# A change to a kernel

A Trainium2 kernel in raw Bass. Each change is traced through the code before it is run; then its result is given, and at the end why.

## The inputs

From the reference program:

~~~python
D_MODEL = 1024
BATCH = 1
SEQ = 512
DEPTH = 2
CTX_LEN = 256
GRID_W = 64
MIX_WIDTH = D_MODEL
GLA_HEADS = 4
GLA_DV = MIX_WIDTH // 2 // GLA_HEADS
GLA_DK = GLA_DV // 2
GLA_RANK = 16
GLA_TAU = 16.0
GLA_CHUNK = 64
GLA_K_W = GLA_HEADS * GLA_DK
GLA_V_W = GLA_HEADS * GLA_DV
FOURIER_GROUPS = 4
FOURIER_WIDTH = MIX_WIDTH // 4
CONV_GROUPS = 4
CONV_WIDTH = MIX_WIDTH - GLA_V_W - FOURIER_WIDTH
CONV_K = 3
FFN_HIDDEN = -(-8 * D_MODEL // (3 * 256)) * 256
RMS_EPS = 1e-6
N_MOD = 6
STATE_COLS = GLA_K_W + GLA_V_W + 2 * GLA_RANK
IN_COLS = STATE_COLS + GLA_K_W + GLA_V_W + FOURIER_WIDTH + 3 * CONV_WIDTH
STATE_SPLITS = [GLA_K_W, GLA_K_W + GLA_V_W, GLA_K_W + GLA_V_W + GLA_RANK]
kernel_name = "hybrid_gla_fourier_conv_dit_block"
_drawn_inputs = setup_inputs
def setup_inputs(seed: int = 0) -> dict:
    key = jax.random.key(seed)
    ks = jax.random.split(key, 24)
    f32 = jnp.float32
    D = D_MODEL
    def nrm(k, shape, scale):
        return jax.random.normal(k, shape, f32) * scale
    def gain(k, shape):
        return 1.0 + 0.05 * jax.random.normal(k, shape, f32)
    return {
        "x": nrm(ks[0], (BATCH, SEQ, D), 1.0),
        "c": nrm(ks[1], (BATCH, D), 1.0),
        "ctx": nrm(ks[2], (BATCH, CTX_LEN, D), 1.0),
        "c_ctx": nrm(ks[3], (D,), 1.0),
        "w_mod": nrm(ks[4], (DEPTH, D, N_MOD * D), 0.5 * D ** -0.5),
        "b_mod": nrm(ks[5], (DEPTH, N_MOD * D), 0.02),
        "g_mix_pre": gain(ks[6], (DEPTH, D)),
        "g_mix_post": gain(ks[7], (DEPTH, D)),
        "g_ffn_pre": gain(ks[8], (DEPTH, D)),
        "g_ffn_post": gain(ks[9], (DEPTH, D)),
        "w_in": nrm(ks[10], (DEPTH, D, IN_COLS), D ** -0.5),
        "w_dec_f": nrm(ks[11], (DEPTH, GLA_RANK, GLA_K_W), GLA_RANK ** -0.5),
        "b_dec_f": nrm(ks[12], (DEPTH, GLA_K_W), 0.1),
        "w_dec_b": nrm(ks[13], (DEPTH, GLA_RANK, GLA_K_W), GLA_RANK ** -0.5),
        "b_dec_b": nrm(ks[14], (DEPTH, GLA_K_W), 0.1),
        "gla_norm_w": gain(ks[15], (DEPTH, GLA_V_W)),
        "conv_w": nrm(ks[16], (DEPTH, CONV_K, CONV_WIDTH), CONV_K ** -0.5),
        "conv_b": nrm(ks[17], (DEPTH, CONV_WIDTH), 0.02),
        "w_out": nrm(ks[18], (DEPTH, MIX_WIDTH, D), MIX_WIDTH ** -0.5),
        "w_ffn_in": nrm(ks[19], (DEPTH, D, 2 * FFN_HIDDEN), D ** -0.5),
        "w_ffn_out": nrm(ks[20], (DEPTH, FFN_HIDDEN, D), FFN_HIDDEN ** -0.5),
    }
def setup_inputs(seed=0):
    import zlib
    import numpy as np
    out = dict(_drawn_inputs(seed))
    spreads = {}
    factors = {'ctx': 2.79,
     'c_ctx': 4.06,
     'g_mix_post': 3.214,
     'g_ffn_post': 3.18,
     'b_dec_f': 4.914,
     'b_dec_b': 4.862,
     'gla_norm_w': 5.357,
     'conv_b': 8.0}
    for name, (base, spread) in spreads.items():
        noise = np.random.default_rng([zlib.crc32(name.encode()), seed]).standard_normal(out[name].shape)
        drawn = base * np.exp(spread * noise) if base else spread * noise
        out[name] = __import__('jax').numpy.asarray(drawn.astype(out[name].dtype))
    for name, factor in factors.items():
        out[name] = (out[name] * factor).astype(out[name].dtype)
    return out
~~~

## The kernel

This version passes the check below. Parts that the changes do not touch are left out, as marked.

~~~python
import itertools
from contextlib import ExitStack
import numpy as np
import concourse.bass as bass
from concourse import mybir
from concourse.alu_op_type import AluOpType as ALU
F32 = mybir.dt.float32
F32R = mybir.dt.float32r
I32 = mybir.dt.int32
ACT = mybir.ActivationFunctionType
P = 128
DEPTH, D, SEQ, CTX = 2, 1024, 512, 256
TOK = SEQ + CTX
KT = D // P
# ... lines 15 to 17 left out
BLOCKS = (8, 8, 6)
# ... lines 19 to 33 left out
MOD_UNIT = {(0, 0): "G0", (0, 1): "N0", (0, 2): "N0", (1, 0): "G0", (1, 1): "G0", (1, 2): "G0"}
X_PIECES = 2
PB, PG, PCW, PCB, PGN, PCOLS = 0, 48, 80, 86, 88, 92
# ... lines 37 to 42 stand in the diff
    return range(max(first, FAST), first + BLOCKS[b])
def normal_pairs(L, b):
    first = sum(BLOCKS[:b])
    return range(first, min(first + BLOCKS[b], FAST) if L == 0 else first + BLOCKS[b])
def tiles_of(L):
    return (4, 5, 0, 1, 2, 3) if L == 0 else (0, 1, 2, 3)
def build_order():
    modk = lambda L, g, ks: order.extend(("modk", L, g, k) for k in ks)
    order = [("pos", 0)]
# ... lines 52 to 78 left out
            steps("res", 0, (0, 1))
# ... lines 80 to 87 left out
                    steps("res", 0, (2 * i + 2, 2 * i + 3))
# ... lines 89 to 94 left out
            steps("nrm", 0, range(3))
# ... lines 96 to 99 left out
            steps("nrm", 0, range(3, KT))
# ... lines 101 to 105 left out
            steps("res", 1, range(KT))
# ... lines 107 to 111 left out
            steps("nrm", 1, range(KT))
# ... lines 113 to 117 left out
            steps("res", 0, range(KT))
# ... lines 119 to 125 left out
                steps("nrm", 0, range(KT))
# ... lines 127 to 129 left out
    for L in range(DEPTH):
# ... lines 131 to 176 left out
        order.append(("msq", L, tiles[-1]))
        if L == 1:
# ... lines 179 to 186 stand in the diff
                order.append(("ffn_in", L, b, first))
            if L == 0:
# ... lines 189 to 193 left out
ORDER = build_order()
def chunks_of(e):
    kind, L = e[0], e[1]
# ... lines 197 to 213 left out
def tokens(L, name=None):
    return TOK if L == 0 or name in STATE_NAMES else SEQ
def segments(T):
    return [(0, SEQ, 0)] + ([(SEQ, TOK, 1)] if T > SEQ else [])
# ... lines 218 to 225 left out
class Plan:
    def __init__(self):
        self.n0, self.full, self.before, self.acc = {}, {}, {}, {}
        n, used, kinds, copies, acc = 0, dict.fromkeys(("A0", "A1", "N0", "N1", "G0", "G1"), 0), {}, {}, 0
        g = 0
        for e in ORDER:
# ... lines 232 to 234 left out
            units = []
            if kind == "modk" and e[3] == 0:
                units = [MOD_UNIT[e[1:3]]]
# ... lines 238 to 259 left out
            elif kind == "o":
                units = [f"A{self.tile_turn(L, e[2])}"]
            elif kind == "wout":
                units = []
# ... lines 264 to 276 left out
            elif kind == "late":
                units = [f"A{e[3] % 2}"]
            elif kind == "mean" or kind == "sq" and e[4] == 0:
                units = [f"N{e[3]}"]
# ... lines 281 to 293 left out
PLAN = Plan()
PIECES = [e for e in ORDER if e[0] == "modk"]
PIECE = {e: i for i, e in enumerate(PIECES)}
MTURN = {e: i + 1 for i, e in enumerate(x for x in ORDER if x[0] == "mturn")}
LOW_V = (0, 3, 5, 7)
SQ, NRM, RES = ({e: i + 1 for i, e in enumerate(x for x in ORDER if x[0] == kind)} for kind in ("sq", "nrm", "res"))
YN = {e: i + 1 for i, e in enumerate(x for x in ORDER if x[0] == "res" and x[1] == 1 and x[4] % 2)}
RSTD = {e: i + 1 for i, e in enumerate(x for x in ORDER if x[0] in ("mean", "rstd"))}
LOWS = {e: i + 1 for own in (True, False)
# ... lines 303 to 305 left out
HALF_SEQ, HALF_CTX = SEQ // 2 + 2, CTX // 2 + 2
# ... lines 307 to 311 left out
X_BACK = {(0, 0): 32, (0, 1): 64, (1, 0): 96}
CHUNKS = [c for e in ORDER for c in chunks_of(e)]
# ... lines 314 to 319 stand in the diff
    return PLAN.n0[PIECES[p - 2]] + RAW + RING - 1
def bass_hybrid_block(nc: bass.Bass, stream, pairs, modw, xT, pos_row, pos_col, cols, wdec, masks, mats, wide, x_keep, out):
    with ExitStack() as ctx:
        def sb(name, shape, dt=F32, stack=None):
            return (stack or ctx).enter_context(nc.sbuf_tensor(name, shape, dt))
        def sem(name):
            return ctx.enter_context(nc.semaphore(name))
        first = ExitStack()
        with first:
            raw0 = sb("raw0", [P, KT - 2, MW], stack=first)
        h_hi = sb("h_hi", [P, KT, TOK], F32R)
        h_lo = sb("h_lo", [P, KT, TOK], F32R)
        raw = sb("raw", [P, RAW, 1024])
        w_hi = sb("w_hi", [P, RING, 1024], F32R)
# ... lines 334 to 340 stand in the diff
        mat = sb("mat", [P, 4 * P + 2 * P + 2])
        chan = sb("chan", [P, 2 * P])
# ... lines 343 to 353 left out
        coef = sb("coef", [P, DEPTH, 6, KT, 2])
# ... lines 355 to 390 left out
            S = sb("S", [P, 2, 12, 2, DV], stack=mix)
# ... lines 392 to 410 left out
        A = [ps("A0", 1024), ps("A1", 1024)]
        N = ps("N", 1024)
        G = [ps("G0", 512), ps("G1", 512)]
        first_in = [sem(f"first_in{j}") for j in range(KT - 2)]
        mod_in, mod_used = [sem(f"mod_in{j}") for j in range(2)], sem("mod_used")
        raw_in = [sem(f"raw_in{j}") for j in range(RAW)]
        hi_done, lo_done, chunk_used = sem("hi_done"), sem("lo_done"), sem("chunk_used")
        free = {u: sem(f"free_{u}") for u in ("A0", "A1", "N0", "N1", "G0", "G1")}
# ... lines 419 to 422 left out
        x_kept, x_back, out_sent = sem("x_kept"), sem("x_back"), sem("out_sent")
# ... lines 424 to 428 left out
        conv_f, conv_hi, conv_ready = sem("conv_f"), sem("conv_hi"), sem("conv_ready")
        qk_ready = sem("qk_ready")
        osq_ready, orstd_ready, yg_ready, yhi_ready, ylo_ready = (
            sem("osq_ready"), sem("orstd_ready"), sem("yg_ready"), sem("yhi_ready"), sem("ylo_ready"))
        ssq_ready, rstd_ready, xnew_ready, sq_ready, sq_used = (
            sem("ssq_ready"), sem("rstd_ready"), sem("xnew_ready"), sem("sq_ready"), sem("sq_used"))
        haff_ready, hhi_ready = sem("haff_ready"), sem("hhi_ready")
# ... lines 436 to 445 stand in the diff
        def col(L, at, n=1):
            return par[:, L * PCOLS + at:L * PCOLS + at + n]
        def turn(L, tt):
            return tiles_of(L).index(tt) % 2
# ... lines 450 to 473 left out
        def halves_of(L, ch):
            for t0, n, at in ((0, SEQ, 0), (SEQ, CTX, HALF_SEQ))[:1 if L else 2]:
                yield fy[:, ch, t0:t0 + n // 2 + 1], A[ch][:, at:at + n // 2 + 1]
                yield fy[:, ch, t0 + n - 1:t0 + n // 2:-1], A[ch][:, 512 + at + 1:512 + at + n // 2]
        def chunk_kind(n):
            return CHUNKS[n][0]
        def y_all(h, tt):
# ... lines 481 to 487 stand in the diff
        T_hi, T_lo = {1: t1_hi, 2: t2_hi, 3: t3_hi, 4: t4_hi}, {1: t1_lo, 2: t2_lo, 3: t3_lo, 4: t4_lo}
        T_f = {1: quarter(t1_f[:, :, :].rearrange("p a b -> p (a b)")), 2: quarter(x_flat[:, H4:2 * H4]),
               3: quarter(x_flat[:, 3 * H4:4 * H4]), 4: quarter(m_flat[:, H4:2 * H4])}
        def y_block(k2, t2):
            return y[:, 4 * k2:4 * k2 + 4, HALF * t2:HALF * t2 + HALF]
        def h_block(k2, t2):
            return [t[:, 4 * k2:4 * k2 + 4, HALF * t2:HALF * t2 + HALF] for t in (h_hi, h_lo)]
        def t_block(j):
            return [t[j] for t in (T_hi, T_lo)]
# ... lines 497 to 513 stand in the diff
            return 5 * q + READ_DVE.index(pos) + 1
        part, up = mrow[:, 0:HALF], ssq[:, 0:TOK]
        lo_half, hi_half = slice(0, HALF), slice(HALF, TOK)
        block = ctx.enter_context(nc.Block())
        @block.sync
        def _(sp):
            sp.dma_start(par[:, :], cols).then_inc(par_in, 16)
            sp.dma_start(one_d[:, :], wide[:, 256:384]).then_inc(one_in, 16)
            def piece(p):
                if p >= KT:
                    sp.wait_ge(mod_used, p - 1 if p >= KT + 2 else p - KT + 1)
                sp.dma_start(piece_at(p), modw[p]).then_inc(first_in[p - 2] if 2 <= p < KT else mod_in[p % 2], 16)
            sp.dma_start(posr[:, :, :], pos_row).then_inc(x_in, 16)
            sp.dma_start(posc[:, :, :], pos_col).then_inc(x_in, 16)
            sp.dma_start(x[:, :, 0:SEQ], xT[:, :, 0:SEQ]).then_inc(x_in, 16)
            for p in range(KT):
                if p == X_PIECES:
# ... lines 531 to 536 stand in the diff
                    if PIECES[p] == ("modk", 1, 1, 0):
                        sp.wait_ge(f_used, 7 * (HID - FAST))
# ... lines 539 to 555 stand in the diff
                    for k in range(0, KT, 2):
                        sp.dma_start(x_keep[:, k:k + 2, :], x[:, k:k + 2, :]).then_inc(x_kept, 16)
                if n >= RAW:
                    sp.wait_ge(lo_done, n - RAW + 1)
                sp.dma_start(raw[:, n % RAW, 0:WIDTH[n]], stream[n, :, 0:WIDTH[n]]).then_inc(raw_in[n % RAW], 16)
                if n == RING - 1:
                    sp.dma_start(wd[:, :], wdec[:, 0, :]).then_inc(wd_in, 16)
# ... lines 563 to 565 left out
        def _(pool):
            done = [0]
            def low(n, i=None):
                at = n + 1
# ... lines 570 to 585 left out
            for e in ORDER:
# ... lines 587 to 591 left out
                if e[0] == "fold":
                    low_until(PLAN.n0[("wout", e[1])])
                    T = tokens(e[1])
                    for ch in range(2):
                        pool.wait_ge(four_hi, 2 * e[1] + ch + 1)
                        pool.tensor_tensor(h_lo[:, 4 + ch, 0:T], fy[:, ch, 0:T], h_hi[:, 4 + ch, 0:T].bitcast(F32),
                                           ALU.subtract).then_inc(four_lo, 1)
                if e[0] == "fast":
                    low_until(n_out(e[2]))
                    for pair in fast_pairs(e[2]):
# ... lines 602 to 611 stand in the diff
                    k, (t0, t1, _) = e[4], span(e)
                    pool.wait_ge(hhi_ready, NRM[e])
                    pool.tensor_tensor(h_lo[:, k, t0:t1], y[:, k, t0:t1], h_hi[:, k, t0:t1].bitcast(F32),
                                       ALU.subtract).then_inc(hlo_ready_p, 1)
            low_until(N_CHUNKS)
        @block.tensor
        def _(pe):
# ... lines 619 to 636 left out
            H = (h_hi, h_lo)
            for e in ORDER:
                kind, L = e[0], e[1]
                n0 = PLAN.n0[e]
                if kind == "modk":
                    g, k = e[2:]
                    p, dst = PIECE[e], mod_bank(L, g)
# ... lines 644 to 820 left out
                elif kind == "ffn_in":
                    first = 4 if e[2] == 0 else 0
                    def ffn_chunk(j, i=None):
                        pe.wait_ge(lo_done, (0 if i is None else 4 * i) + (n0 + j + 1))
                        pe.wait_ge(free[f"A{j % 2}"], (0 if i is None else 2 * i) + (PLAN.acc[e][j % 2] + j // 2))
                        project(A[j % 2], n0 + j, segments(tokens(L)), H).then_inc(chunk_used, 1)
# ... lines 827 to 830 left out
                            ffn_chunk(j, i)
# ... lines 832 to 841 stand in the diff
                            pe.wait_ge(f_lo_v, 2 * q + LOW_S.index(pos) + 1)
                        else:
                            pe.wait_ge(f_lo, 5 * q + LOW_P.index(pos) + 1)
                        wh, wl, (hi, lo) = f_weight(w_hi, q, pos), f_weight(w_lo, q, pos), moving[pos]
                        for k in range(4):
                            cols = slice(k * P, (k + 1) * P)
                            for a, b, p in ((wh, hi, 0), (wh, lo, 1), (wl, hi, 2)):
# ... lines 849 to 859 stand in the diff
                            if q == 0 and pos == 3:
                                pe.wait_ge(t1_moved, 2)
                            product(q, pos)
# ... lines 863 to 871 stand in the diff
                            pe.wait_ge(g_ready, last)
                    with pe.Fori(0, KT // 4, 1) as i:
# ... lines 874 to 879 stand in the diff
                    unit_free(e)
                    t0, t1, _ = span(e)
                    pe.wait_ge(ssq_ready, sums_before(L, e[2]) + KT * (e[3] + 1))
                    pe.matmul(N[:, 512 * e[3]:512 * e[3] + t1 - t0], one_d[:, :], ssq[:, t0:t1],
# ... lines 884 to 894 left out
        def _(act):
# ... lines 896 to 900 left out
            def high(n, i=None, per=4, width=None):
# ... lines 902 to 906 left out
                src = raw[:, n % RAW, 0:width]
# ... lines 908 to 910 left out
            def normalise(e, used):
                t0, t1, _ = span(e)
                u, b = PLAN.before[used][0]
                act.activation(rstd[:, t0:t1], N[:, 512 * e[3]:512 * e[3] + t1 - t0], ACT.Ln,
                               bias=eps[:, 0:1]).then_inc(free[u], 1)
# ... lines 916 to 920 left out
                           ACT.Silu).then_inc(csil_ready, 1)
# ... lines 922 to 933 stand in the diff
                for pos in ((0, 1), (2, 3), (4, 5), (6,))[step]:
                    fast_hi(fast_pairs(b)[0] - FAST, pos)
            def fast_pair(b, q, last):
                gp = q + FAST - sum(BLOCKS[:b])
                at = 7 * q
# ... lines 939 to 945 left out
                act.wait_ge(f_used, at + 1)
                act.activation(part, bank(q, 0), ACT.Copy).then_inc(f_got, 1)
                if not last:
                    fast_hi(q + 1, 0)
                act.wait_ge(f_used, at + 2)
                if last:
# ... lines 952 to 965 stand in the diff
                if last:
                    high(n_out(b) + 2)
                else:
                    fast_hi(q + 1, 5)
                act.wait_ge(f_used, at + 7)
                if last:
                    high(n_out(b) + 3)
                else:
                    fast_hi(q + 1, 6)
                act.wait_ge(f_gated, q + 1)
                act.activation(g_hi[:, gp:gp + 1, :], sqb[:, 0:1, :], ACT.Copy).then_inc(ghi_ready, 1)
            for e in ORDER:
                kind, L = e[0], e[1]
                n0, nc_ = PLAN.n0[e], len(chunks_of(e))
                if kind == "modk":
                    if e[3] == KT - 1:
                        at = MTURN[("mturn", L, e[2])]
# ... lines 983 to 989 left out
                elif kind == "proj":
                    name, j, _ = W_IN[e[2]]
                    T = tokens(L, name)
# ... lines 993 to 999 left out
                    src = A[PLAN.acc[e]]
# ... lines 1001 to 1003 left out
                    dst = {"lr": lrT[0:32, 0:T], "k": kT[:, j % 2, 0:T], "v": vst[:, j % 2, 0:T], "q": qT[:, j % 2, 0:T],
# ... lines 1005 to 1020 left out
                elif kind == "turn":
                    j = e[2]
                    act.wait_ge(full["turn"], PLAN.full[e])
                    dst = ktok[:, :, j * P:(j + 1) * P] if j < 2 else vtok[:, :, (j - 2) * P:(j - 1) * P]
# ... lines 1025 to 1054 left out
                elif kind == "gate":
# ... lines 1056 to 1058 left out
                    src = G[g][:, :].rearrange("p (r w t) -> p r w t", r=2, w=2)
# ... lines 1060 to 1077 left out
                elif kind == "msq":
# ... lines 1079 to 1087 left out
                    act.activation(y_all(h_hi, e[2]), rb[:, b, :, :].rearrange("p (q r) t -> p q r t", q=2), ACT.Copy).then_inc(yhi_ready, 1)
                elif kind == "wout":
                    act.wait_ge(ylo_ready, 6 * L + len(tiles_of(L)))
                    for k in range(0, KT, 4):
                        act.dma_start(x[:, k:k + 4, :], x_keep[:, k:k + 4, :]).then_inc(x_back, 16)
# ... lines 1093 to 1102 stand in the diff
                        c = n0 + 2 * q
                        if q < 2:
                            high(c + RING)
                        elif q == 2:
                            first_hi(0, 0)
# ... lines 1108 to 1113 stand in the diff
                            first_hi(0, 2)
                        act.wait_ge(free["A1"], PLAN.acc[e][1] + q + 1)
# ... lines 1116 to 1122 stand in the diff
                    for pair in fast_pairs(e[2]):
                        fast_pair(e[2], pair - FAST, pair == fast_pairs(e[2])[-1])
                elif kind == "ffn_in":
# ... lines 1126 to 1174 left out
                    act.wait_ge(sq_used, SQ[("sq",) + e[1:] + (KT - 1,)])
                    normalise(e, ("sq",) + e[1:] + (0,))
# ... lines 1177 to 1186 stand in the diff
                elif e == ("head", -1, 1, 0, 0):
                    for j in range(RAW, RING):
# ... lines 1189 to 1201 left out
        def _(dve):
# ... lines 1203 to 1210 left out
            def gather(L, g):
                a, b = 16 * g, 16 * g + 16
                src = mod_bank(L, g)[:, 0:512].rearrange("p (m r) -> p m r", r=32)
# ... lines 1214 to 1216 left out
            def coefficients(L, a, b):
                for w in range(a // KT, b // KT):
                    src = modT[:, w * KT:(w + 1) * KT, :]
                    for v in range(2):
                        if w % 3 == 0:
                            m = dve.tensor_copy(coef[:, L, w, :, v], src[:, :, v])
                        else:
                            gain = col(L, PG + KT * {1: 0, 2: 1, 4: 2, 5: 3}[w], KT)
# ... lines 1225 to 1243 stand in the diff
                dve.wait_ge(sums_ready, 4 * q + 3)
# ... lines 1245 to 1256 stand in the diff
                a, b = {1: (y_block(0, 1), y_block(0, 0)), 3: (y_block(1, 1), y_block(0, 1)),
                        2: (y_block(1, 1), T_f[1]), 4: (y_block(1, 0), T_f[2])}[j]
                dve.tensor_tensor(T_f[j], a, b, ALU.subtract).then_inc(t_sum, 1)
            def t_lows(j):
                dve.wait_ge(t_sum, 4)
                dve.wait_ge(t_hi, {1: 1, 3: 2, 2: 3, 4: 4}[j])
                dve.tensor_tensor(T_lo[j][:, :, :], T_f[j], T_hi[j][:, :, :].bitcast(F32), ALU.subtract).then_inc(t_lo, 1)
            def fast_pair(b, q, last):
                gp = q + FAST - sum(BLOCKS[:b])
                at = 7 * q
                step = lambda ins, n: (ins.then_inc(f_step, 1), dve.wait_ge(f_step, 2 * q + n))
                if q == 0:
                    dve.wait_ge(chunk_used, n_out(b))
                    dve.wait_ge(t_lo, 4)
                    dve.tensor_copy(h_block(0, 1)[1], T_lo[1][:, :, :].bitcast(F32)).then_inc(t1_moved, 1)
                dve.wait_ge(f_got, got(q, 0))
# ... lines 1273 to 1298 stand in the diff
                dve.wait_ge(f_silu, q + 1)
                dve.wait_ge(f_sum, summed(q, 6))
                dve.tensor_tensor(sil[:, 0:TOK], sil[:, 0:TOK], up, ALU.mult).then_inc(f_gated, 1)
                dve.wait_ge(ghi_ready, q + FAST + 1)
                dve.tensor_tensor(g_lo[:, gp:gp + 1, :], sqb[:, 0:1, :], g_hi[:, gp:gp + 1, :].bitcast(F32),
                                  ALU.subtract).then_inc(g_ready, 1)
            for e in ORDER:
# ... lines 1306 to 1321 left out
                elif kind == "proj":
                    name, j, _ = W_IN[e[2]]
                    T = tokens(L, name)
# ... lines 1325 to 1386 left out
                elif kind == "dft":
                    T = tokens(L)
# ... lines 1389 to 1432 left out
                elif kind == "msq":
# ... lines 1434 to 1440 left out
                    for h in range(HEADS):
                        at = (h % 2) * 2 + h // 2
# ... lines 1443 to 1448 left out
                elif kind == "ffn_out" and L == 0 and e[2] < 2:
                    for j in range(KT):
                        dve.wait_ge(free[f"A{j % 2}"], PLAN.acc[e][j % 2] + j // 2)
                        dve.wait_ge(chunk_used, n0 + j + 1)
                        ym, src = y[:, j, :], A[j % 2][:, 0:TOK]
# ... lines 1454 to 1457 left out
                elif kind in ("wout", "ffn_out"):
                    last = kind == "wout" or e[2] == 2
                    add = kind == "ffn_out" and e[2] > 0
# ... lines 1461 to 1467 left out
                    with dve.Fori(0, KT // 4, 1) as i:
                        for j in range(4):
                            ym = y[:, bass.ds(4 * i + j, 1), t0:t1]
                            src = A[j % 2][:, t0:t1].rearrange("p (a t) -> p a t", a=1)
# ... lines 1472 to 1483 left out
                elif kind == "take":
# ... lines 1485 to 1487 left out
                    ym, src = y[:, m, t0:t1], A[m % 2][:, t0:t1]
                    dve.wait_ge(chunk_used, PLAN.n0[late] + 1)
                    q = dve.tensor_tensor(ym, src, ym, ALU.add) if w else dve.tensor_copy(ym, src)
                    q.then_inc(free[f"A{m % 2}"], 1)
                    read_out(dve, late)
                    link(dve.tensor_tensor(sil[:, t0:t1], ym, ym, ALU.mult))
# ... lines 1494 to 1506 stand in the diff
                        dve.wait_ge(free["A0"], PLAN.acc[e][0] + q + 1)
                        dve.wait_ge(chunk_used, n0 + 2 * q + 2)
                        dve.tensor_tensor(sil[:, 0:TOK], sil[:, 0:TOK], A[1][:, 0:TOK], ALU.mult).then_inc(free["A1"], 1)
                        if q == 2:
                            first_sums(0, 0)
                        dve.wait_ge(ghi_ready, q + 1)
# ... lines 1513 to 1524 stand in the diff
                    for pair in fast_pairs(e[2]):
                        fast_pair(e[2], pair - FAST, pair == fast_pairs(e[2])[-1])
                elif kind == "ffn_in":
# ... lines 1528 to 1533 left out
                            dve.tensor_tensor(sil[:, 0:T], sil[:, 0:T], A[1][:, 0:T], ALU.mult).then_inc(free["A1"], 1)
# ... lines 1535 to 1551 left out
                elif kind == "nrm":
# ... lines 1553 to 1556 left out
                    dve.scalar_tensor_tensor(y[:, k, t0:t1], x[:, k, t0:t1], coef[:, L, 3 * w + 1, k, v:v + 1],
                                             rstd[:, t0:t1], ALU.mult, ALU.mult).then_inc(haff_ready, 1)
# ... lines 1559 to 1571 stand in the diff
    dft = {}
# ... lines 1573 to 1577 left out
    for e in ORDER:
        for i, c in enumerate(chunks_of(e)):
            dst = out[PLAN.n0[e] + i]
# ... lines 1581 to 1600 left out
    for (_, L, g, k), dst in zip(PIECES, out):
        w = a["w_mod"][L][k * P:(k + 1) * P, MW * g:MW * (g + 1)].reshape(P, 4, 4, P)
        dst[...] = w.transpose(0, 2, 1, 3)
    return out.reshape(len(PIECES), P, MW)
def constants():
# ... lines 1606 to 1609 left out
    before, after = same & (s_ <= t_), same & (s_ >= t_)
# ... lines 1611 to 1626 left out
    pos = np.concatenate([enc(row), enc(c)], -1).astype(np.float32)
# ... lines 1628 to 1636 left out
    masks, mats, wide, pos = constants()
    column = lambda v: v.reshape(-1, P).T
    cols = []
    for L in range(DEPTH):
# ... lines 1641 to 1644 left out
    for L in range(DEPTH):
# ... lines 1646 to 1663 left out
    args.append(nc.dram_tensor("x_keep", (P, KT, TOK), F32, kind="Internal").ap())
# ... lines 1665 to 1667 left out
    got = r.results[0]["out_0_dram"]
    return _np.ascontiguousarray(got.transpose(1, 0, 2).reshape(D, SEQ).T)[None]
~~~

## The check

Each version is built for the chip and then run in the instruction-level simulator with its race detector on. The run must end, and the outputs must be finite and agree with the reference within bounds. A version can fail by a data race, a semaphore race, a deadlock, NaN or inf, wrong values, a read of memory that it has not written, or a refusal by the build. The simulator fills memory that was never written with NaN and refuses most reads of bytes that still belong to an earlier tile.

## Change 1, to the kernel above

~~~diff
--- before.py
+++ after.py
@@ -37,6 +37,7 @@
 FAST = 4
 HALF = TOK // 2
 LOW_P, LOW_S = (0, 1, 2, 5, 6), (3, 4)
+WHOLE = {0: (1, 1), 1: (1, 2), 6: (2, 2)}
 READ_ACT, READ_DVE = (0, 3), (1, 2, 4, 5, 6)
 def fast_pairs(b):
     first = sum(BLOCKS[:b])
@@ -179,8 +180,6 @@
             modk(1, 2, range(4))
         order.append(("wout", L))
         tail(L, 0)
-        if L == 0:
-            order.append(("spill", 0))
         first = 0
         for b, nb in enumerate(BLOCKS):
             if normal_pairs(L, b):
@@ -314,6 +313,7 @@
 WIDTH = [width(c) for c in CHUNKS]
 RAW, RING = 2, 4
 N_CHUNKS = PLAN.total
+FIRST_FFN = PLAN.n0[("ffn_in", 0, 0, 0)]
 def piece_before(p):
     if PIECES[p][1:3] == (1, 1) and PIECES[p][3] < 2:
         return PLAN.n0[("ffn_out", 0, 2)] + RAW + RING
@@ -334,7 +334,8 @@
         ring_low, pieces_t = ExitStack(), ExitStack()
         with ring_low:
             w_lo = sb("w_lo", [P, RING, 1024], F32R, stack=ring_low)
-        w_sum = sb("w_sum", [P, RING, 1024])
+        raw_q = sb("raw_q", [P, 2, 1024])
+        w_sum = sb("w_sum", [P, 4, 512])
         par = sb("par", [P, DEPTH * PCOLS + 16])
         wd = sb("wd", [33, 512])
         mask = sb("mask", [P, 2, P], I32)
@@ -436,10 +437,10 @@
         yn_ready = sem("yn_ready")
         hlo_ready_p, hlo_ready_v = sem("hlo_ready_p"), sem("hlo_ready_v")
         pair_in, sums_ready, f_hi, f_lo, f_used = (
-            sem("pair_in"), sem("sums_ready"), sem("f_hi"), sem("f_lo"), sem("f_used"))
+            [sem(f"pair_in{j}") for j in range(2)], sem("sums_ready"), sem("f_hi"), sem("f_lo"), sem("f_used"))
         f_lo_v, f_got, f_sum, f_step = sem("f_lo_v"), sem("f_got"), sem("f_sum"), sem("f_step")
         f_silu, f_gated = sem("f_silu"), sem("f_gated")
-        t_sum, t_hi, t_lo, t1_moved = sem("t_sum"), sem("t_hi"), sem("t_lo"), sem("t1_moved")
+        t_sum, t_hi, t_lo, t1_moved, h_whole = sem("t_sum"), sem("t_hi"), sem("t_lo"), sem("t1_moved"), sem("h_whole")
         coef_step, mrow_ready, mod_turned = sem("coef_step"), sem("mrow_ready"), sem("mod_turned")
         ghi_ready, g_ready = sem("ghi_ready"), sem("g_ready")
         dve_step, act_step = sem("dve_step"), sem("act_step")
@@ -481,7 +482,10 @@
             return h[:, 0:4, tt * P:(tt + 1) * P].rearrange("p (r q) t -> p q r t", q=2)
         def quarter(t):
             return t.rearrange("p (k t) -> p k t", k=4)
-        ring_f = lambda q, pos: f_weight(w_sum, q, pos)
+        def ring_f(q, pos):
+            return w_sum[:, (2, 3, 4, 5).index(pos), :]
+        def pair_raw(q, j):
+            return (raw if q % 2 else raw_q)[:, j, :]
         x_flat = x[:, :, :].rearrange("p a b -> p (a b)")
         m_flat = mraw[:, :, :].rearrange("p a b -> p (a b)")
         H4 = 4 * HALF
@@ -497,17 +501,28 @@
         def n_out(b):
             return PLAN.n0[("ffn_out", 0, b)]
         def ring_half(q, pos):
-            b = next(b for b in range(len(BLOCKS)) if q + FAST in fast_pairs(b))
+            b = block_of(q)
             h = (2 * (n_out(b) % RING) + pos) % (2 * RING)
             return h // 2, slice(h % 2 * 512, h % 2 * 512 + 512)
         def f_weight(t, q, pos):
             s, cols = ring_half(q, pos)
             return t[:, s, cols]
-        A_RAW = {(1, 1): raw[:, 0, 0:512], (1, 2): raw[:, 0, 512:1024], (2, 1): raw[:, 1, 0:512], (2, 2): raw[:, 1, 512:1024]}
-        BANKS = [A[0][:, 0:HALF], A[0][:, 512:512 + HALF], A[1][:, 0:HALF], A[1][:, 512:512 + HALF],
-                 N[:, 0:HALF], N[:, 512:512 + HALF], G[0][:, 0:HALF], G[1][:, 0:HALF]]
+        def A_raw(q, i, j):
+            return pair_raw(q, i - 1)[:, 512 * (j - 1):512 * j]
+        BANKS = [N[:, 0:HALF], N[:, 512:512 + HALF], G[0][:, 0:HALF], G[1][:, 0:HALF],
+                 A[0][:, 0:HALF], A[0][:, 512:512 + HALF], A[1][:, 0:HALF], A[1][:, 512:512 + HALF]]
+        BANK_UNIT = ("N0", "N1", "G0", "G1", "A0", "A0", "A1", "A1")
+        def block_of(q):
+            return next(b for b in range(len(BLOCKS)) if q + FAST in fast_pairs(b))
+        def in_block(q, pos):
+            return 7 * (q + FAST - fast_pairs(block_of(q))[0]) + pos
         def bank(q, pos):
-            return BANKS[(7 * q + pos) % 8]
+            return BANKS[in_block(q, pos) % 8]
+        def readers(b, units):
+            last = fast_pairs(b)[-1] - FAST
+            uses = [(q, pos) for q in (last - 1, last) for pos in range(7)][-8:]
+            uses = [u for u in uses if BANK_UNIT[in_block(*u) % 8] in units]
+            return max([got(*u) for u in uses if u[1] in READ_ACT], default=0), max([summed(*u) for u in uses if u[1] in READ_DVE], default=0)
         def got(q, pos):
             return 2 * q + READ_ACT.index(pos) + 1
         def summed(q, pos):
@@ -531,6 +546,14 @@
                     sp.dma_start(x[:, :, SEQ:TOK], xT[:, :, SEQ:TOK]).then_inc(ctx_in, 16)
                     sp.dma_start(ident[:, :], wide[:, 512:640]).then_inc(ident_in, 16)
                 piece(p)
+            def pair_read(q):
+                sp.wait_ge(f_lo, 5 * (q + 1))
+                sp.wait_ge(sums_ready, 4 * (q + 1))
+            def pair(q):
+                if q > 1:
+                    pair_read(q - 2)
+                for j in range(2):
+                    sp.dma_start(pair_raw(q, j), pairs[q, :, j, :]).then_inc(pair_in[q % 2], 16)
             p = KT
             for n in range(N_CHUNKS):
                 while p < len(PIECES) and piece_before(p) <= n:
@@ -539,17 +562,17 @@
                     piece(p)
                     p += 1
                 for b in range(len(BLOCKS)):
+                    if n == n_out(b) - RING:
+                        pair(fast_pairs(b)[0] - FAST)
                     if n == n_out(b):
                         sp.wait_ge(lo_done, n)
-                        for pair in fast_pairs(b):
-                            q = pair - FAST
-                            if q:
-                                sp.wait_ge(f_lo, 5 * q)
-                                sp.wait_ge(sums_ready, 4 * q)
-                            for j in range(2):
-                                sp.dma_start(raw[:, j, :], pairs[q, :, j, :]).then_inc(pair_in, 16)
-                        sp.wait_ge(f_lo, 5 * (q + 1))
-                        sp.wait_ge(sums_ready, 4 * (q + 1))
+                        for m in fast_pairs(b)[1:]:
+                            pair(m - FAST)
+                        pair_read(fast_pairs(b)[-1] - FAST)
+                if n == FIRST_FFN + RING:
+                    sp.wait_ge(xnew_ready, KT + RES[("res", 0, 0, 1, KT - 1)])
+                    for s in range(0, KT, 4):
+                        sp.dma_start(x_keep[:, s:s + 4, :], x[:, s:s + 4, :]).then_inc(x_kept, 16)
                 if n == RAW:
                     sp.wait_ge(xnew_ready, KT)
                     sp.wait_ge(ctx_in, 16)
@@ -602,10 +625,8 @@
                         q = pair - FAST
                         for pos in LOW_P:
                             lo = f_weight(w_lo, q, pos)
-                            src = {0: A_RAW[1, 1], 1: A_RAW[1, 2], 6: A_RAW[2, 2]}.get(pos, ring_f(q, pos))
+                            src = A_raw(q, *WHOLE[pos]) if pos in WHOLE else ring_f(q, pos)
                             pool.wait_ge(f_hi, 7 * q + pos + 1)
-                            if pos == 2:
-                                pool.wait_ge(sums_ready, 4 * q + 4)
                             pool.tensor_tensor(lo, src, f_weight(w_hi, q, pos).bitcast(F32), ALU.subtract).then_inc(f_lo, 1)
                 if e[0] == "nrm" and e[4] not in LOW_V:
                     low_until(PLAN.n0[e] + (RAW if PLAN.n0[e] == 0 else RING - 1))
@@ -832,10 +853,14 @@
                 elif kind == "fast":
                     moving = [h_block(0, 0), h_block(1, 0), t_block(2), h_block(0, 1), t_block(3), h_block(1, 1), t_block(4)]
                     def product(q, pos):
+                        m = in_block(q, pos)
+                        u = BANK_UNIT[m % 8]
                         before = divmod(7 * q + pos - 8, 7)
-                        if before[0] >= 0 and before[1] in READ_ACT:
+                        if m < 8 and (e[2] == 0 or u[0] == "A"):
+                            pe.wait_ge(free[u], PLAN.acc[e][u])
+                        elif m >= 8 and before[1] in READ_ACT:
                             pe.wait_ge(f_got, got(*before))
-                        elif before[0] >= 0:
+                        elif m >= 8:
                             pe.wait_ge(f_sum, summed(*before))
                         dst = bank(q, pos)
                         if pos in LOW_S:
@@ -849,11 +874,8 @@
                                 m = pe.matmul(dst, a[:, cols], b[:, k, :], start=(k == 0 and p == 0),
                                               stop=(k == 3 and p == 2))
                         m.then_inc(f_used, 1)
-                    for i, pair in enumerate(fast_pairs(e[2])):
+                    for pair in fast_pairs(e[2]):
                         q = pair - FAST
-                        if i == 0:
-                            for u in ("A0", "A1") if e[2] else ("A0", "A1", "N0", "N1", "G0", "G1"):
-                                pe.wait_ge(free[u], PLAN.acc[e][u])
                         for pos in range(7):
                             if q == 0 and pos == 2:
                                 pe.wait_ge(t_lo, 4)
@@ -863,9 +885,6 @@
                 elif kind == "ffn_out":
                     last = 1 + HID * L + sum(BLOCKS[:e[2] + 1])
                     pe.wait_ge(g_ready, last - 1)
-                    if L == 0:
-                        pe.wait_ge(f_got, 2 * (sum(BLOCKS[:e[2] + 1]) - FAST))
-                        pe.wait_ge(f_sum, 5 * (sum(BLOCKS[:e[2] + 1]) - FAST))
                     ranges = segments(tokens(L)) if e[2] < 2 else [parts(e)[0]]
                     def ready(k):
                         if k == BLOCKS[e[2]] - 1:
@@ -874,6 +893,10 @@
                         for j in range(4):
                             pe.wait_ge(lo_done, 4 * i + (n0 + j + 1))
                             pe.wait_ge(free[f"A{j % 2}"], 2 * i + (PLAN.acc[e][j % 2] + j // 2))
+                            if L == 0 and j < 2:
+                                taken, added = readers(e[2], ("A0",) if j == 0 else BANK_UNIT)
+                                pe.wait_ge(f_got, taken)
+                                pe.wait_ge(f_sum, added)
                             project(A[j % 2], n0 + j, ranges, (g_hi, g_lo), K=BLOCKS[e[2]],
                                     ready=ready).then_inc(chunk_used, 1)
                 elif kind == "mean":
@@ -922,12 +945,11 @@
             act.preload_act_table_set(LN_SET)
             act.wait_ge(eps_set, 1)
             def fast_hi(q, pos):
-                src = {0: A_RAW[1, 1], 1: A_RAW[1, 2], 6: A_RAW[2, 2]}
-                if pos in src:
-                    act.wait_ge(pair_in, 32 * (q + 1))
+                if pos in WHOLE:
+                    act.wait_ge(pair_in[q % 2], 32 * (q // 2 + 1))
                 else:
                     act.wait_ge(sums_ready, 4 * q + {3: 2, 2: 2, 4: 3, 5: 4}[pos])
-                src = src.get(pos, ring_f(q, pos))
+                src = A_raw(q, *WHOLE[pos]) if pos in WHOLE else ring_f(q, pos)
                 act.activation(f_weight(w_hi, q, pos), src, ACT.Copy).then_inc(f_hi, 1)
             def first_hi(b, step):
                 act.wait_ge(chunk_used, n_out(b) - 3 + step)
@@ -952,14 +974,18 @@
                     high(n_out(b))
                 else:
                     fast_hi(q + 1, 1)
+                if not last:
+                    act.wait_ge(f_used, at + 3)
+                    fast_hi(q + 1, 2)
                 act.wait_ge(f_used, at + 4)
                 act.wait_ge(g_ready, q + FAST + 1)
                 act.activation(up[:, hi_half], bank(q, 3), ACT.Copy).then_inc(f_got, 1)
                 if last:
                     high(n_out(b) + 1)
                 else:
-                    for pos in (2, 3, 4):
-                        fast_hi(q + 1, pos)
+                    fast_hi(q + 1, 3)
+                    act.wait_ge(f_used, at + 5)
+                    fast_hi(q + 1, 4)
                 act.wait_ge(f_sum, summed(q, 5))
                 act.activation(sil[:, 0:TOK], sil[:, 0:TOK], ACT.Silu).then_inc(f_silu, 1)
                 act.wait_ge(f_used, at + 6)
@@ -1093,10 +1119,6 @@
                     with act.Fori(0, KT // 4, 1) as i:
                         for j in range(4):
                             high(n0 + j + RING, i)
-                elif kind == "spill":
-                    act.wait_ge(xnew_ready, KT + RES[("res", 0, 0, 1, KT - 1)])
-                    for s in range(0, KT, 4):
-                        act.dma_start(x_keep[:, s:s + 4, :], x[:, s:s + 4, :]).then_inc(x_kept, 16)
                 elif kind == "ffn_in" and L == 0:
                     act.preload_act_table_set("silu_and_others")
                     for q in range(FAST):
@@ -1108,6 +1130,12 @@
                         act.wait_ge(chunk_used, c + 1)
                         act.wait_ge(g_ready, q + 1)
                         act.activation(sil[:, 0:TOK], A[0][:, 0:TOK], ACT.Silu).then_inc(free["A0"], 1)
+                        if q == 0:
+                            act.wait_ge(hlo_ready_v, LOWS[("nrm", 0, 1, 1, LOW_V[-1])])
+                            for k in LOW_V:
+                                for t0, t1, v in segments(TOK):
+                                    act.activation(y[:, k, t0:t1], y[:, k, t0:t1], ACT.Identity,
+                                                   bias=coef[:, 0, 3, k, v:v + 1]).then_inc(h_whole, 1)
                         if q < 2:
                             high(c + 1 + RING)
                         elif q == 3:
@@ -1116,7 +1144,7 @@
                         act.activation(g_hi[:, q:q + 1, :], sqb[:, 0:1, :], ACT.Copy).then_inc(ghi_ready, 1)
                         if q >= 2:
                             first_hi(0, 2 * q - 3)
-                        for j in ((1, 3, 2), (4,), (), ())[q]:
+                        for j in ((), (1, 3, 2, 4), (), ())[q]:
                             act.wait_ge(t_sum, {1: 1, 3: 2, 2: 3, 4: 4}[j])
                             act.activation(T_hi[j][:, :, :], T_f[j], ACT.Copy).then_inc(t_hi, 1)
                 elif kind == "fast":
@@ -1177,10 +1205,9 @@
                 elif kind == "nrm":
                     k, (t0, t1, v) = e[4], span(e)
                     act.wait_ge(haff_ready, NRM[e])
-                    whole = k not in LOW_V or (L == 0 and e[2] == 1)
-                    dst = y if whole else h_hi
+                    dst = h_hi if k in LOW_V else y
                     m = act.activation(dst[:, k, t0:t1], y[:, k, t0:t1], ACT.Identity, bias=coef[:, L, 3 * e[2], k, v:v + 1])
-                    if whole:
+                    if k not in LOW_V:
                         link(m)
                         m = act.activation(h_hi[:, k, t0:t1], y[:, k, t0:t1], ACT.Copy)
                     m.then_inc(hhi_ready, 1)
@@ -1225,19 +1252,23 @@
                             m = dve.scalar_tensor_tensor(coef[:, L, w, :, v], src[:, :, v], 1.0 if w % 3 == 1 else 0.0,
                                                          gain, ALU.add, ALU.mult)
                 m.then_inc(coef_step, 1)
-            def early_sums(q):
-                dve.wait_ge(pair_in, 32 * (q + 1))
-                s1, s2 = ring_f(q, 3), ring_f(q, 2)
-                dve.tensor_tensor(s1, A_RAW[2, 1], A_RAW[2, 2], ALU.add).then_inc(sums_ready, 1)
-                dve.wait_ge(sums_ready, 4 * q + 1)
-                dve.tensor_tensor(s2, s1, A_RAW[1, 1], ALU.subtract).then_inc(sums_ready, 1)
-            def late_sum(q, pos):
-                s2, s = ring_f(q, 2), ring_f(q, pos)
-                if pos == 4:
-                    dve.tensor_tensor(s, A_RAW[1, 1], A_RAW[2, 1], ALU.subtract).then_inc(sums_ready, 1)
+            def weight_sum(q, pos):
+                s1, s2, s = ring_f(q, 3), ring_f(q, 2), ring_f(q, pos)
+                if pos == 3:
+                    dve.wait_ge(pair_in[q % 2], 32 * (q // 2 + 1))
+                    if q:
+                        dve.wait_ge(f_hi, 7 * q - 1)
+                        dve.wait_ge(f_lo, 5 * q - 1)
+                    a, b, op = A_raw(q, 2, 1), A_raw(q, 2, 2), ALU.add
+                elif pos == 2:
+                    dve.wait_ge(sums_ready, 4 * q + 1)
+                    a, b, op = s1, A_raw(q, 1, 1), ALU.subtract
+                elif pos == 4:
+                    a, b, op = A_raw(q, 1, 1), A_raw(q, 2, 1), ALU.subtract
                 else:
                     dve.wait_ge(sums_ready, 4 * q + 2)
-                    dve.tensor_tensor(s, A_RAW[1, 2], s2, ALU.subtract).then_inc(sums_ready, 1)
+                    a, b, op = A_raw(q, 1, 2), s2, ALU.subtract
+                dve.tensor_tensor(s, a, b, op).then_inc(sums_ready, 1)
             def sum_low(q, pos):
                 lo = f_weight(w_lo, q, pos)
                 dve.wait_ge(f_hi, 7 * q + pos + 1)
@@ -1245,12 +1276,9 @@
                 dve.tensor_tensor(lo, ring_f(q, pos), f_weight(w_hi, q, pos).bitcast(F32), ALU.subtract).then_inc(f_lo_v, 1)
             def first_sums(b, step):
                 q = fast_pairs(b)[0] - FAST
-                dve.wait_ge(chunk_used, n_out(b) - 2 + step)
-                if step == 0:
-                    early_sums(q)
-                else:
-                    late_sum(q, 4)
-                    late_sum(q, 5)
+                for pos in ((3, 2), (4, 5))[step]:
+                    weight_sum(q, pos)
+                if step:
                     sum_low(q, 3)
                     sum_low(q, 4)
             def t_sums(j):
@@ -1273,26 +1301,28 @@
                 dve.wait_ge(f_used, at + 2)
                 dve.wait_ge(g_ready, q + FAST + 1)
                 dve.tensor_tensor(sil[:, lo_half], part, bank(q, 1), ALU.add).then_inc(f_sum, 1)
+                if not last:
+                    weight_sum(q + 1, 3)
                 dve.wait_ge(f_used, at + 3)
                 dve.wait_ge(f_sum, summed(q, 1))
                 dve.tensor_tensor(part, part, bank(q, 2), ALU.add).then_inc(f_sum, 1)
                 if not last:
-                    dve.wait_ge(f_used, at + 4)
-                    early_sums(q + 1)
+                    weight_sum(q + 1, 2)
+                    weight_sum(q + 1, 4)
                 dve.wait_ge(f_got, got(q, 3))
                 dve.wait_ge(f_sum, summed(q, 2))
                 step(dve.tensor_tensor(sil[:, hi_half], part, up[:, hi_half], ALU.add), 1)
                 dve.wait_ge(f_used, at + 5)
                 dve.tensor_tensor(part, part, bank(q, 4), ALU.add).then_inc(f_sum, 1)
                 if not last:
-                    late_sum(q + 1, 4)
+                    weight_sum(q + 1, 5)
                 dve.wait_ge(f_sum, summed(q, 4))
                 step(dve.tensor_tensor(up[:, hi_half], part, up[:, hi_half], ALU.add), 2)
+                if not last:
+                    sum_low(q + 1, 3)
                 dve.wait_ge(f_used, at + 6)
                 dve.tensor_tensor(sil[:, hi_half], sil[:, hi_half], bank(q, 5), ALU.add).then_inc(f_sum, 1)
                 if not last:
-                    late_sum(q + 1, 5)
-                    sum_low(q + 1, 3)
                     sum_low(q + 1, 4)
                 dve.wait_ge(f_used, at + 7)
                 dve.tensor_tensor(up[:, lo_half], part, bank(q, 6), ALU.add).then_inc(f_sum, 1)
@@ -1494,13 +1524,6 @@
                     dve.wait_ge(ssq_ready, sums_before(L, w) + KT + m)
                     dve.tensor_tensor(ssq[:, t0:t1], ssq[:, t0:t1], sil[:, t0:t1], ALU.add).then_inc(ssq_ready, 1)
                 elif kind == "ffn_in" and L == 0:
-                    dve.wait_ge(hhi_ready, NRM[("nrm", 0, 1, 1, KT - 1)])
-                    dve.wait_ge(x_kept, 96)
-                    dve.wait_ge(mod_used, PIECE[("modk", 1, 0, KT - 1)] + 1)
-                    t_sums(1)
-                    t_sums(3)
-                    dve.wait_ge(t_sum, 1)
-                    t_sums(2)
                     for q in range(FAST):
                         if q == 3:
                             first_sums(0, 1)
@@ -1513,12 +1536,19 @@
                         dve.tensor_tensor(g_lo[:, q:q + 1, :], sqb[:, 0:1, :], g_hi[:, q:q + 1, :].bitcast(F32),
                                           ALU.subtract).then_inc(g_ready, 1)
                         if q == 0:
+                            dve.wait_ge(hhi_ready, NRM[("nrm", 0, 1, 1, KT - 1)])
+                            dve.wait_ge(h_whole, 2 * len(LOW_V))
+                            dve.wait_ge(x_kept, 96)
+                            dve.wait_ge(mod_used, PIECE[("modk", 1, 0, KT - 1)] + 1)
+                            t_sums(1)
+                            t_sums(3)
+                            dve.wait_ge(t_sum, 1)
+                            t_sums(2)
                             dve.wait_ge(t_sum, 3)
                             t_sums(4)
-                            t_lows(1)
                         elif q == 1:
-                            t_lows(3)
-                            t_lows(2)
+                            for j in (1, 3, 2):
+                                t_lows(j)
                         elif q == 2:
                             t_lows(4)
                 elif kind == "fast":
@@ -1559,13 +1589,9 @@
                     for j in ((k - 1, k) if k == KT - 1 else (k - 1,)):
                         if j in LOW_V:
                             dve.wait_ge(hhi_ready, NRM[("nrm", L, w, s, j)])
-                            if L == 0 and w == 1:
-                                dve.tensor_tensor(h_lo[:, j, t0:t1], y[:, j, t0:t1], h_hi[:, j, t0:t1].bitcast(F32),
-                                                  ALU.subtract).then_inc(hlo_ready_v, 1)
-                            else:
-                                dve.scalar_tensor_tensor(h_lo[:, j, t0:t1], y[:, j, t0:t1], coef[:, L, 3 * w, j, v:v + 1],
-                                                         h_hi[:, j, t0:t1].bitcast(F32), ALU.add,
-                                                         ALU.subtract).then_inc(hlo_ready_v, 1)
+                            dve.scalar_tensor_tensor(h_lo[:, j, t0:t1], y[:, j, t0:t1], coef[:, L, 3 * w, j, v:v + 1],
+                                                     h_hi[:, j, t0:t1].bitcast(F32), ALU.add,
+                                                     ALU.subtract).then_inc(hlo_ready_v, 1)
 def stream_layout(a):
     out = np.zeros((N_CHUNKS, P, 1024), np.float32)
     ang = lambda n: 2 * np.pi * (np.outer(np.arange(n), np.arange(n)) % n) / n
~~~

### Trace

1. The hunks in order.
- `WHOLE` names the three positions read straight from a raw pair. The `spill` event leaves `ORDER`. `FIRST_FFN` is added.
- `w_sum` shrinks from `[P, RING, 1024]` to `[P, 4, 512]`, and `raw_q` `[P, 2, 1024]` is allocated before it.
- `pair_in` becomes two semaphores, and `h_whole` is new.
- `ring_f` indexes `w_sum` by position. `pair_raw` selects `raw_q` for even q and `raw` for odd q.
- `BANKS` is permuted and counted per block through `in_block`. `readers` is new.
- SP: `pair(first)` moves to `n_out(b) - RING`, and the spill of `x` moves to SP at `FIRST_FFN + RING`.
- Pool: the `sums_ready, 4 * q + 4` wait at pos 2 goes.
- PE: `free` waits become per bank, and `f_got`/`f_sum` waits become per bank group.
- ACT: `fast_hi` is spread out. `y` is made whole in place for `LOW_V` after q 0's Silu, and the `T_hi` copies move.
- DVE: `weight_sum` replaces `early_sums`/`late_sum` and runs behind earlier `f_used` waits. The t sums move after q 0. The h_lo path loses its special case.

2. Pair semaphores. FAST = 4 and BLOCKS = (8, 8, 6) give q = 0..3, 4..11 and 12..17. Each pair adds 32 to `pair_in[q % 2]`, and the waiters ask for `32 * (q // 2 + 1)`: q=0 gives 32, q=1 gives 32, q=2 gives 64, q=17 gives 288. Could pair q+2 fill the count early? `pair(q)` first runs `pair_read(q - 2)`, which needs `f_lo` 5(q-1) and `sums_ready` 4(q-1), so both readers have passed their waits. Both DMAs of a pair share one semaphore, but only their full sum is waited for. This closes.

3. Reuse of `raw`. Odd q goes to `raw`; the first is q=1, issued at `n_out(0)` after `sp.wait_ge(lo_done, n)`. `pair_read(last)` precedes the next stream chunk. Pool's pos 6 wait on `f_hi` 7q+7 covers ACT's reads, and `sums_ready` 4(q+1) covers DVE's. This closes.

4. Space. The old `w_sum` took 4*1024*4 = 16384 bytes per partition. The new buffers take 2*1024*4 = 8192 for `raw_q` and 4*512*4 = 8192 for `w_sum`. Growth is nil.

5. Where do these bytes lie? The contiguous context reads `with ring_low:`, then `w_lo = sb("w_lo", [P, RING, 1024], F32R, stack=ring_low)`, then at the outer indent `raw_q` and `w_sum`. Leaving the `with` frees `w_lo` before `raw_q` is allocated. The same idiom puts `h_hi` over `raw0`. So the next 16384 bytes taken are those of `w_lo`, if the allocator hands freed space out again.

6. The old code's waits test that reading. Old `ring_f` was `f_weight(w_sum, q, pos)`, with the same shape and half as `f_weight(w_lo, q, pos)`, so the low part was formed in place.
- Pool at pos 2 waited `sums_ready` 4q+4. Writing lo(2) is a hazard to the pos 5 sum, which reads s2, only if lo(2) lands on s2.
- DVE ran `early_sums(q + 1)` only after `f_used` at+4. Writing s1 conflicts with PE's product 3 only if s1 lies on `w_lo`'s pos 3 half.
- `late_sum(q + 1, 4)` came after at+5 and pos 5 after at+6, the same pattern.

A ring-sized `w_sum` of which four halves per pair are used also fits only an overlay. The old `w_sum` therefore sat exactly on `w_lo`.

7. The new layout follows: `raw_q[:, 0:2, :]` covers `w_lo` slots 0 and 1, and `w_sum[:, 0:4, :]` covers slots 2 and 3 (pos 2 and 3 in slot 2, pos 4 and 5 in slot 3).

8. First trip. Block 0 has normal pairs 0..3, hence 8 chunks. With F = `FIRST_FFN`, `n_out(0)` = F+8. SP reaches n = F+4 and runs `pair(0)`. As q is not above 1 it waits for nothing and issues `sp.dma_start(pair_raw(q, j), ...)` for j = 0, 1 into `raw_q`. The last wait SP passed was at n = F+3: `lo_done` ≥ F+2. Lows of F+2 and F+3 may be pending, and PE may still read lows of F..F+3.

9. Does anything order this DMA against `w_lo` slots 0 and 1? Any four consecutive chunks fill all four ring slots, so two of F..F+3 lie there, and two of F+4..F+7 are written there by Pool later. PE's reads are announced by `chunk_used`, which SP does not wait for here. Pool's pending lows of F+2 and F+3, in slots 0 and 1, do not wait for `pair_in[0]`. The DMA write is therefore unordered with PE's reads and with those pending lows. The Trainium skill's DMA page gives the completion semaphore as the order an author has, and none stands between these accesses.

10. Values suffer too. Pool's lows of F+4..F+7 overwrite the slots holding pair 0 before `fast_hi(0, 0)` and `weight_sum(0, 3)` read them. Later, `weight_sum(q + 1, 3)` waits only `f_hi` and `f_lo` counts of pair q, while PE still reads `w_lo` halves in slot 2 or 3. `first_sums` has also lost its `chunk_used` wait. The DVE writes race as well.

11. Spill. At F+4, after `pair(0)`, SP waits for `xnew_ready` of the last res and sends two DMAs, bringing `x_kept` to 64+32 = 96. DVE waits for 96 after q=0. SP needs nothing from DVE's q=1 to get there, so there is no cycle.

12. In-place `y`. ACT waits for the last `LOW_V` low, so DVE's reads of unbiased `y` are finished. It adds `h_whole` 4 × 2 = 8, and DVE waits `2 * len(LOW_V)` = 8 before `t_sums(1)`. ACT then runs the `T_hi` copies at q=1, after DVE's sums of q=0. This closes with no cycle.

13. Banks. Products 0..3 of a block use N0, N1, G0, G1, then A0 and A1. Block 0 waits for every unit's `free`. In blocks 1 and 2 the first four skip it, since the preceding `ffn_out` waited `readers(..., BANK_UNIT)` at j = 1 and does not use N or G. From m = 8, `before` is eight products back in the same block. This closes.

14. Weighing. The control changes in steps 2, 3, 11, 12 and 13 close. The fault is the overlay: `raw_q` and `w_sum` occupy `w_lo`, and the waits that made the overlay safe are gone. It is met first at `pair(0)`, at stream index F+4, a DMA write unordered with Pool and PE accesses. Wrong values would follow, but the race is met before any output is compared. The forecast is a data race; what remains open is whether the allocator hands the freed bytes out again, which step 6 supports strongly.

Verdict before the run: it fails with a data race (chance of passing: 13 in 100).

### Result

The version failed with a data race.

~~~text
RaceCondition: Single-core race (core 0)
WRITE(raw_q) without proper synchronization with prior op READ(w_lo) which is PE instruction #1986, but this WRITE is only synchronized with PE instructions through #1983. The current op is SDMA packets on HWDGE queue of SP (qSPDynamicHW) engines 0,1,2,3,4,5,6,7,8,9,10,11,12,13,14,15 (#93 on engine 0).
Prior Instruction I-3442 :  PE Matmult out=[dt.float32@A0_set+512:[[1024, 128], [1, 256]]] in=[dt.float32r@h_hi_set+512:[[6144, 128], [1, 256]], dt.float32r@w_lo_set:[[4096, 128], [1, 128]]] start_tensor_calc=False stop_tensor_calc=False tile_size=(128, 128) tile_position=(0, 0) 
Current Instruction I-214 :  SP DMACopy out=[dt.float32@raw_q_set:[[2048, 128], [1, 1024]]] in=[dt.float32@pairs_set:[[2048, 128], [1, 1024]]] queue=qSPDynamicHW mode=Copy oob_is_err=True cce_op=AluOpType.bypass single_packet=False ant_dge_precooked=True  update:S[pair_in0]+=16
~~~

## Trying a fix

Steps 5 to 9 found it. The `WRITE(raw_q)` is I-214 on qSPDynamicHW, updating `pair_in0`; I-3442 reads `w_lo`, and the write is ordered only through PE #1983, not #1986. Live printed tensors likely leave no 16384 bytes, so pairs return to `raw` and in-place sums regain their guards.

~~~diff
--- before.py
+++ after.py
@@ -335,6 +335,5 @@
         with ring_low:
             w_lo = sb("w_lo", [P, RING, 1024], F32R, stack=ring_low)
-        raw_q = sb("raw_q", [P, 2, 1024])
-        w_sum = sb("w_sum", [P, 4, 512])
+        w_sum = sb("w_sum", [P, RING, 1024])
         par = sb("par", [P, DEPTH * PCOLS + 16])
         wd = sb("wd", [33, 512])
@@ -484,7 +483,7 @@
             return t.rearrange("p (k t) -> p k t", k=4)
         def ring_f(q, pos):
-            return w_sum[:, (2, 3, 4, 5).index(pos), :]
+            return f_weight(w_sum, q, pos)
         def pair_raw(q, j):
-            return (raw if q % 2 else raw_q)[:, j, :]
+            return raw[:, j, :]
         x_flat = x[:, :, :].rearrange("p a b -> p (a b)")
         m_flat = mraw[:, :, :].rearrange("p a b -> p (a b)")
@@ -551,6 +550,6 @@
                 sp.wait_ge(sums_ready, 4 * (q + 1))
             def pair(q):
-                if q > 1:
-                    pair_read(q - 2)
+                if q:
+                    pair_read(q - 1)
                 for j in range(2):
                     sp.dma_start(pair_raw(q, j), pairs[q, :, j, :]).then_inc(pair_in[q % 2], 16)
@@ -563,9 +562,7 @@
                     p += 1
                 for b in range(len(BLOCKS)):
-                    if n == n_out(b) - RING:
-                        pair(fast_pairs(b)[0] - FAST)
                     if n == n_out(b):
                         sp.wait_ge(lo_done, n)
-                        for m in fast_pairs(b)[1:]:
+                        for m in fast_pairs(b):
                             pair(m - FAST)
                         pair_read(fast_pairs(b)[-1] - FAST)
@@ -628,4 +625,6 @@
                             src = A_raw(q, *WHOLE[pos]) if pos in WHOLE else ring_f(q, pos)
                             pool.wait_ge(f_hi, 7 * q + pos + 1)
+                            if pos == 2:
+                                pool.wait_ge(sums_ready, 4 * q + 4)
                             pool.tensor_tensor(lo, src, f_weight(w_hi, q, pos).bitcast(F32), ALU.subtract).then_inc(f_lo, 1)
                 if e[0] == "nrm" and e[4] not in LOW_V:
@@ -1277,4 +1276,5 @@
             def first_sums(b, step):
                 q = fast_pairs(b)[0] - FAST
+                dve.wait_ge(chunk_used, n_out(b) - 2 + step)
                 for pos in ((3, 2), (4, 5))[step]:
                     weight_sum(q, pos)
@@ -1302,12 +1302,11 @@
                 dve.wait_ge(g_ready, q + FAST + 1)
                 dve.tensor_tensor(sil[:, lo_half], part, bank(q, 1), ALU.add).then_inc(f_sum, 1)
-                if not last:
-                    weight_sum(q + 1, 3)
                 dve.wait_ge(f_used, at + 3)
                 dve.wait_ge(f_sum, summed(q, 1))
                 dve.tensor_tensor(part, part, bank(q, 2), ALU.add).then_inc(f_sum, 1)
                 if not last:
+                    dve.wait_ge(f_used, at + 4)
+                    weight_sum(q + 1, 3)
                     weight_sum(q + 1, 2)
-                    weight_sum(q + 1, 4)
                 dve.wait_ge(f_got, got(q, 3))
                 dve.wait_ge(f_sum, summed(q, 2))
@@ -1316,5 +1315,5 @@
                 dve.tensor_tensor(part, part, bank(q, 4), ALU.add).then_inc(f_sum, 1)
                 if not last:
-                    weight_sum(q + 1, 5)
+                    weight_sum(q + 1, 4)
                 dve.wait_ge(f_sum, summed(q, 4))
                 step(dve.tensor_tensor(up[:, hi_half], part, up[:, hi_half], ALU.add), 2)
@@ -1324,4 +1323,5 @@
                 dve.tensor_tensor(sil[:, hi_half], sil[:, hi_half], bank(q, 5), ALU.add).then_inc(f_sum, 1)
                 if not last:
+                    weight_sum(q + 1, 5)
                     sum_low(q + 1, 4)
                 dve.wait_ge(f_used, at + 7)
~~~

Each sum now lands on its own low half only after `f_used` at+4, at+5 or at+6, or after `chunk_used` for a block's first pair; Pool spares s2 until `sums_ready` 4q+4. Pairs follow one another through `raw`, and space equals the passing kernel's. The spill, banks, ACT order and late t sums stay. The main risk is a second fault there, above all a left-out placement of `t1_f` or `t1_hi` that collides with their later use. Chance of passing: 72 in 100.

The patched version passed the check.

The pass confirms, in the simulator only (the patched version was not run on a chip), that this set of edits clears the reported race and leaves no other fault that the check meets. It is a cure: the early DMA is gone and the in-place sums wait again. It gives up the second pair buffer, the prefetch at `n_out(b) - RING` and the earlier sums. The SP spill, the per-bank waits and the later t sums stay. That no 16384 bytes were free was a guess at left-out allocations and was not tested; no hunk was tested alone.

## Why change 1 failed

The rule comes from the allocation code and the message: a write under one name of shared bytes must be ordered after the earlier reads and writes under the other name. Before the change, pairs went only to `raw`, and `chunk_used` and `f_used` held back the sums that overlay `w_lo`.

A chip could be harmed: the DMA could replace weights before PE reads them, and by the Trainium skill's DMA page the DMA engines do not wait on semaphores themselves: any wait is made by the issuing sequencer, and SP makes none on `chunk_used` here.

The trace in hindsight. The forecast was right. Steps 5, 8 and 9 decided it. Step 5 guessed that the allocator reuses freed bytes, and the message settles that.

Step 10 is false twice. "waits only `f_hi` and `f_lo` counts": `weight_sum` at pos 3 also waits `pair_in`, and `f_used` at+2 precedes the call. "overwrite the slots holding pair 0 before `fast_hi(0, 0)`": its wait, `chunk_used` F+5, guarantees the low part of F+4 only; whether the lows of F+6 and F+7 are written by then is left to timing, so the overwrite is possible but not certain.

Its second race, `w_sum` against PE's reads of `w_lo`, is likely, but no run showed it. The patched version guards against it with `chunk_used` in `first_sums` and `f_used` at+4 before `weight_sum(q + 1, 3)`.

To carry over. When a new buffer is allocated after an `ExitStack` has released another that is still in use, map the shared bytes and check that each write under either name, by a DMA or by an engine, is ordered after the other name's earlier readers (`chunk_used` here) as well as its writers (`lo_done`).
